# Mixer input norm: transposing raw tokens, running the K projection before the row scale is known, and applying the scale afterwards

A Trainium2 kernel in raw Bass, reviewed for correctness before it was run.

## The reference

~~~python
import math
import jax, jax.numpy as jnp
from jax import lax
import numpy as np
D_MODEL = 1024
BATCH = 1
SEQ = 256
DEPTH = 1
DEC_BATCH = 8
DEC_SEQ = 1
PAST_LEN = 2048
PAGE_SIZE = 128
MIX_W = D_MODEL
CONV_W = MIX_W // 2
CONV_GROUPS = 4
CONV_K = 3
RET_W = MIX_W // 2
RET_HEADS = 4
RET_HD = RET_W // RET_HEADS
RET_CHUNK = 128
ROPE_BASE = 10000.0
PROJ_W = 3 * CONV_W + 4 * RET_W
N_EXPERTS = 32
TOP_K = 4
D_FF = D_MODEL
SWIGLU_LIMIT = 7.0
SWIGLU_ALPHA = 1.702
EXPERT_BLOCK = 128
RMS_EPS = 1e-6
GN_EPS = 1e-5
kernel_name = "hymba_conv_retention_moe_step"
def rmsnorm(x, g):
    xf = x.astype(jnp.float32)
    y = xf * lax.rsqrt(jnp.mean(xf * xf, axis=-1, keepdims=True) + RMS_EPS)
    return (y * g.astype(jnp.float32)).astype(x.dtype)
def rotary(x, positions):
    half = x.shape[-1] // 2
    inv = ROPE_BASE ** (-jnp.arange(half, dtype=jnp.float32) / half)
    ang = positions.astype(jnp.float32)[:, None] * inv[None, :]
    cos, sin = jnp.cos(ang), jnp.sin(ang)
    x1, x2 = x[..., :half], x[..., half:]
    return jnp.concatenate([x1 * cos - x2 * sin, x1 * sin + x2 * cos], axis=-1)
def retention_chunk(S, q, k, v, log_gamma):
    c = q.shape[2]
    pos = jnp.arange(c, dtype=jnp.float32)
    diff = pos[:, None] - pos[None, :]
    causal = diff >= 0
    lg = log_gamma[:, None, None]
    decay = jnp.where(causal, jnp.exp(lg * jnp.where(causal, diff, 0.0)), 0.0)
    scores = jnp.einsum('bhqd,bhkd->bhqk', q, k) * decay[None]
    inner = jnp.einsum('bhqk,bhkd->bhqd', scores, v)
    xi = jnp.exp(log_gamma[:, None] * (pos[None, :] + 1.0))
    cross = jnp.einsum('bhqd,bhde->bhqe', q * xi[None, :, :, None], S)
    zeta = jnp.exp(log_gamma[:, None] * (c - 1.0 - pos[None, :]))
    S_new = jnp.exp(log_gamma * c)[None, :, None, None] * S + jnp.einsum(
        'bhkd,bhke->bhde', k * zeta[None, :, :, None], v)
    return S_new, inner + cross
def retention(q, k, v, S0, log_gamma):
    B, H, L, hd = q.shape
    c = min(RET_CHUNK, L)
    n = L // c
    def to_chunks(t):
        return t.reshape(B, H, n, c, hd).transpose(2, 0, 1, 3, 4)
    S, o = lax.scan(lambda s, qkv: retention_chunk(s, qkv[0], qkv[1], qkv[2], log_gamma),
                    S0, (to_chunks(q), to_chunks(k), to_chunks(v)))
    o = o.transpose(1, 2, 0, 3, 4).reshape(B, H, L, hd)
    return o, S
def token_mixer(xn, pos_offset, conv_state, ret_state, w_in, conv_w, ret_norm, w_out):
    B, L, _ = xn.shape
    proj = xn @ w_in
    cuts = [CONV_W, 2 * CONV_W, 3 * CONV_W, 3 * CONV_W + RET_W,
            3 * CONV_W + 2 * RET_W, 3 * CONV_W + 3 * RET_W]
    xc, gb, gc, q, k, v, g = jnp.split(proj, cuts, axis=-1)
    u = gc * xc
    buf = jnp.concatenate([conv_state.astype(u.dtype), u], axis=1)
    conv_out = sum(conv_w[j] * buf[:, j:j + L] for j in range(CONV_K))
    a_out = gb * conv_out
    new_conv = buf[:, L:]
    positions = pos_offset + jnp.arange(L, dtype=jnp.int32)
    def heads(t):
        return t.astype(jnp.float32).reshape(B, L, RET_HEADS, RET_HD).transpose(0, 2, 1, 3)
    qh = rotary(heads(q), positions)
    kh = rotary(heads(k), positions) * (RET_HD ** -0.5)
    vh = heads(v)
    log_gamma = jnp.log(1.0 - 2.0 ** (-5.0 - jnp.arange(RET_HEADS, dtype=jnp.float32)))
    o, new_ret = retention(qh, kh, vh, ret_state.astype(jnp.float32), log_gamma)
    mu = jnp.mean(o, axis=-1, keepdims=True)
    var = jnp.mean((o - mu) ** 2, axis=-1, keepdims=True)
    o = (o - mu) * lax.rsqrt(var + GN_EPS)
    o = o * ret_norm.astype(jnp.float32).reshape(RET_HEADS, RET_HD)[None, :, None, :]
    o = o.transpose(0, 2, 1, 3).reshape(B, L, RET_W).astype(xn.dtype)
    r_out = jax.nn.silu(g) * o
    y = jnp.concatenate([a_out, r_out], axis=-1) @ w_out
    return y, new_conv, new_ret
def moe(xn, w_router, b_router, w_up, b_up, w_down, b_down):
    Bt, L, D = xn.shape
    x = xn.reshape(-1, D)
    T = x.shape[0]
    logits = (x @ w_router + b_router).astype(jnp.float32)
    top_vals, top_idx = lax.top_k(logits, TOP_K)
    gates = jax.nn.softmax(top_vals, axis=-1).astype(x.dtype)
    N = T * TOP_K
    flat_e = top_idx.reshape(-1).astype(jnp.int32)
    order = jnp.argsort(flat_e).astype(jnp.int32)
    sorted_e = flat_e[order]
    counts = jnp.bincount(flat_e, length=N_EXPERTS).astype(jnp.int32)
    padded = (counts + EXPERT_BLOCK - 1) // EXPERT_BLOCK * EXPERT_BLOCK
    start = jnp.cumsum(counts) - counts
    pend = jnp.cumsum(padded)
    pstart = pend - padded
    dest = pstart[sorted_e] + (jnp.arange(N, dtype=jnp.int32) - start[sorted_e])
    n_blocks = -(-N // EXPERT_BLOCK) + N_EXPERTS
    R = n_blocks * EXPERT_BLOCK
    row_token = jnp.full((R,), T, jnp.int32).at[dest].set(order // TOP_K)
    x_pad = jnp.concatenate([x, jnp.zeros((1, D), x.dtype)], axis=0)
    x_rows = x_pad[row_token].reshape(n_blocks, EXPERT_BLOCK, D)
    block_e = jnp.clip(jnp.searchsorted(pend, jnp.arange(n_blocks, dtype=jnp.int32) * EXPERT_BLOCK,
                                        side='right'), 0, N_EXPERTS - 1)
    def expert_block(args):
        xb, e = args
        h = xb @ w_up[e] + b_up[e]
        h_glu = jnp.minimum(h[:, :D_FF], SWIGLU_LIMIT)
        h_lin = jnp.clip(h[:, D_FF:], -SWIGLU_LIMIT, SWIGLU_LIMIT)
        act = h_glu * jax.nn.sigmoid(SWIGLU_ALPHA * h_glu) * (h_lin + 1.0)
        return act @ w_down[e] + b_down[e]
    y_rows = lax.map(expert_block, (x_rows, block_e)).reshape(R, D)
    dest_of_assign = jnp.zeros((N,), jnp.int32).at[order].set(dest)
    y_assign = y_rows[dest_of_assign].reshape(T, TOP_K, D)
    y = jnp.einsum('tk,tkd->td', gates, y_assign)
    return y.reshape(Bt, L, D)
def decoder_layer(x, pos_offset, conv_state, ret_state, norm_mix, w_in, conv_w, ret_norm,
                  w_out, norm_ffn, w_router, b_router, w_up, b_up, w_down, b_down):
    mix, new_conv, new_ret = token_mixer(rmsnorm(x, norm_mix), pos_offset, conv_state, ret_state,
                                         w_in, conv_w, ret_norm, w_out)
    h = x + mix
    h = h + moe(rmsnorm(h, norm_ffn), w_router, b_router, w_up, b_up, w_down, b_down)
    return h, new_conv, new_ret
def setup_inputs(seed: int = 0) -> dict:
    key = jax.random.key(seed)
    ks = jax.random.split(key, 20)
    f32 = jnp.float32
    nrm = lambda k, s, sc: jax.random.normal(k, s, f32) * sc
    return {
        "x_prompt": nrm(ks[0], (BATCH, SEQ, D_MODEL), 1.0),
        "x_sample": nrm(ks[1], (DEC_BATCH, DEC_SEQ, D_MODEL), 1.0),
        "state_conv": nrm(ks[2], (DEPTH, DEC_BATCH, CONV_K - 1, CONV_W), 1.0),
        "state_ret": nrm(ks[3], (DEPTH, DEC_BATCH, RET_HEADS, RET_HD, RET_HD), 0.5),
        "norm_mix": 1.0 + nrm(ks[4], (DEPTH, D_MODEL), 0.02),
        "w_in": nrm(ks[5], (DEPTH, D_MODEL, PROJ_W), D_MODEL ** -0.5),
        "conv_w": nrm(ks[6], (DEPTH, CONV_K, CONV_W), CONV_K ** -0.5),
        "ret_norm": 1.0 + nrm(ks[7], (DEPTH, RET_W), 0.02),
        "w_out": nrm(ks[8], (DEPTH, MIX_W, D_MODEL), MIX_W ** -0.5),
        "norm_ffn": 1.0 + nrm(ks[9], (DEPTH, D_MODEL), 0.02),
        "w_router": nrm(ks[10], (DEPTH, D_MODEL, N_EXPERTS), D_MODEL ** -0.5),
        "b_router": nrm(ks[11], (DEPTH, N_EXPERTS), 0.01),
        "w_up": nrm(ks[12], (DEPTH, N_EXPERTS, D_MODEL, 2 * D_FF), D_MODEL ** -0.5),
        "b_up": nrm(ks[13], (DEPTH, N_EXPERTS, 2 * D_FF), 0.01),
        "w_down": nrm(ks[14], (DEPTH, N_EXPERTS, D_FF, D_MODEL), D_FF ** -0.5),
        "b_down": nrm(ks[15], (DEPTH, N_EXPERTS, D_MODEL), 0.01),
        "norm_final": 1.0 + nrm(ks[16], (D_MODEL,), 0.02),
    }
def reference(x_prompt, x_sample, state_conv, state_ret, norm_mix, w_in, conv_w, ret_norm,
              w_out, norm_ffn, w_router, b_router, w_up, b_up, w_down, b_down, norm_final):
    hp, hs = x_prompt, x_sample
    conv_p, ret_p, conv_s, ret_s = [], [], [], []
    for l in range(DEPTH):
        params = (norm_mix[l], w_in[l], conv_w[l], ret_norm[l], w_out[l], norm_ffn[l],
                  w_router[l], b_router[l], w_up[l], b_up[l], w_down[l], b_down[l])
        zero_conv = jnp.zeros((hp.shape[0], CONV_K - 1, CONV_W), hp.dtype)
        zero_ret = jnp.zeros((hp.shape[0], RET_HEADS, RET_HD, RET_HD), jnp.float32)
        hp, cp, rp = decoder_layer(hp, 0, zero_conv, zero_ret, *params)
        hs, cs, rs = decoder_layer(hs, PAST_LEN, state_conv[l], state_ret[l], *params)
        conv_p.append(cp); ret_p.append(rp); conv_s.append(cs); ret_s.append(rs)
    y_prompt = rmsnorm(hp, norm_final)
    y_sample = rmsnorm(hs, norm_final)
    return (y_prompt, y_sample, jnp.stack(conv_p), jnp.stack(ret_p), jnp.stack(conv_s), jnp.stack(ret_s))
_drawn_inputs = setup_inputs
def setup_inputs(seed=0):
    import zlib
    import numpy as np
    out = dict(_drawn_inputs(seed))
    spreads = {}
    factors = {'ret_norm': 4.154, 'b_router': 2.799, 'b_up': 8.0, 'b_down': 22.117, 'norm_final': 8.176}
    for name, (base, spread) in spreads.items():
        noise = np.random.default_rng([zlib.crc32(name.encode()), seed]).standard_normal(out[name].shape)
        drawn = base * np.exp(spread * noise) if base else spread * noise
        out[name] = __import__('jax').numpy.asarray(drawn.astype(out[name].dtype))
    for name, factor in factors.items():
        out[name] = (out[name] * factor).astype(out[name].dtype)
    return out
~~~

## The kernel before

This version passed the check below.

Parts that the change does not touch are left out, as marked.

~~~python
from contextlib import ExitStack
import concourse.bass as bass
from concourse import mybir
F32 = mybir.dt.float32
BF16 = mybir.dt.bfloat16
I32 = mybir.dt.int32
U32 = mybir.dt.uint32
ALU = mybir.AluOpType
ACT = mybir.ActivationFunctionType
AX = mybir.AxisListType
P = 128
D = 1024
SEQ = 256
NS = 8
T = SEQ + NS
CT = 3
CONV_W = 512
HEADS = 4
HD = 128
CHUNK = 128
PROJ = 7 * 512
E = 32
TOP = 4
FF = 1024
KT = D // P
CAP = 64
OVER = -(-T // CAP)
LIMIT = 7.0
ALPHA = 1.702
RMS_EPS = 1e-6
GN_EPS = 1e-5
W = 256
UC = 4
DC = 2
CPR = UC + DC
FIRST = CPR
RING = 9
HALVES = 10
TOK = [(0, 128), (128, 128), (256, NS)]
FIRST_IN = (2, 0, 1)
XC, GB, GC, Q, K, V, G = range(7)
ORDER = [K, Q, V, GC, XC, G, GB]
def hybrid_layer(nc, x_prompt, x_sample, state_conv, state_ret, norm_mix, w_in, conv_w, ret_norm, w_out,
# ... lines 44 to 49 left out
    with ExitStack() as top:
        def make(ctx):
            def sb(name, shape, dt=F32):
                return ctx.enter_context(nc.sbuf_tensor(name, shape, dt))
            return sb
        def sem(name):
            return top.enter_context(nc.semaphore(name))
# ... lines 57 to 78 left out
        bank = top.enter_context(nc.psum_tensor("bank", [P, 8, 512], F32))
# ... lines 80 to 104 left out
        with ExitStack() as ph:
# ... lines 106 to 133 left out
            u_s = lay(6560, HEADS, NS)
            small = lay(6704, 16)
            state = ring_a[:, 5, :].rearrange("p (d e) -> p d e", e=HD)
            outer = ring_a[:, 4, :].rearrange("p (d e) -> p d e", e=HD)
            sample32 = h_tok[0:HEADS * NS, 0, 0:3 * HD].rearrange("p (a d) -> p a d", a=3)
            k_part = h_tok[:, 1, 0:32]
            q_part = h_tok[:, 1, 32:64]
            v_part = h_tok[:, 1, 64:64 + HD]
            o_part = h_tok[:, 1, 192:192 + HD]
            scores = h_tok[:, 2, :].rearrange("p (c h n) -> p c h n", c=2, h=HEADS)
            q_xi = h_tok[:, 0, 512:1024].rearrange("p (h n) -> p h n", h=HEADS)
            state1 = h_tok[:, 1, 512:1024].rearrange("p (h n) -> p h n", h=HEADS)
            g_pairs = k_tok[0:4, 0, 0:2, :].rearrange("p h e -> p (h e)")
            nc_t = lay(6592, HEADS, 2 + NS)
            nc_rows = shared[0:2 + NS, 0:CONV_W]
            b_rt = lay(6720, E)
            UPPER, MEAN, ONES, DECAY = 0, 1, 2, 3
            HTS, COUNT, BUP = 4, 7, (7, 2)
            PART, LOGIT, RANK = (1, 1, 1), (0, 0, 7), (4, 4, 5)
            HT0, HT1 = (5, 7), (5, 0, 2)
            C1 = (3, 6)
            stack = lay(6432, E)
            parts = [lay(3808 + 128 * c, TOK[c][1]) for c in range(CT)]
            wo_slot = [ring_b[:, pair, at:at + 2 * FF].rearrange("p (k w) -> p k w", k=4)
                       for pair in (0, 2) for at in (0, 2 * FF)]
            decay = square[:, DECAY:DECAY + HEADS, :]
            x_in = [sem(f"x_in{c}") for c in range(CT)]
            const_in = sem("const_in")
            ident_in = sem("ident_in")
            rows_in = sem("rows_in")
            misc_in = sem("misc_in")
            state_in = sem("state_in")
            win = [sem(f"win{s}") for s in range(2)]
            v_chain = sem("v_chain")
            g_chain = sem("g_chain")
            ssq_done = sem("ssq_done")
            x_scaled = sem("x_scaled")
            rows_t = sem("rows_t")
            vec_ready = sem("vec_ready")
            norm_in = sem("norm_in")
            norm_psum = sem("norm_psum")
            norm_ready = sem("norm_ready")
            xt_psum1 = sem("xt_psum1")
            xt_act = sem("xt_act")
            xt_dve = sem("xt_dve")
            proj_psum = sem("proj_psum")
            proj_out = sem("proj_out")
            rotated = sem("rotated")
            part_lg = sem("part_lg")
            kv_tok_psum = sem("kv_tok_psum")
            kv_tok = sem("kv_tok")
            s_tok_psum = sem("s_tok_psum")
            s_tok = sem("s_tok")
            s_packed = sem("s_packed")
            sc_psum = sem("sc_psum")
            sc_ready = sem("sc_ready")
# ... lines 190 to 242 left out
            ONEH = CT * TOP * E
# ... lines 244 to 246 left out
            BU = (64, 96)
# ... lines 248 to 255 left out
            XT = [[bank[:, 4 + 2 * c + half, :].rearrange("p (k t) -> p k t", k=4) for half in range(2)] for c in range(2)]
# ... lines 257 to 319 left out
            w_in_v = w_in[0].rearrange("(k p) n -> p k n", p=P)
            def mix_src(j):
                at = ORDER[j // 2] * 512 + j % 2 * W
                return w_in_v[:, :, at:at + W]
# ... lines 324 to 335 left out
            H, Y, X, HT, C = 0, 2, 3, 4, 6
            YL, CL = (Y, H), (C, HT)
            SUMS = CT * (E + 1)
            LAST = E * CPR
            BIAS = 20
            FOLD = 26
# ... lines 342 to 350 left out
            def greatest_load(eng):
                eng.wait_ge(counted, 1)
                return eng.value_load(most[0:1, 0:1], min_val=0, max_val=T)
            def each_overflow(eng, greatest, body, at_round=None, after=None):
                k = eng.alloc_register(f"rounds_{eng.engine.name}")
                eng.reg_mov(k, 0)
# ... lines 357 to 360 left out
                        with eng.Fori(0, E) as e:
                            count = eng.value_load(counts[0:1, bass.ds(e, 1)], min_val=0, max_val=T)
                            with eng.If(count > r * CAP):
                                body(e, eng.snap(k, min_val=0, max_val=E * OVER))
                                eng.reg_add(k, k, 1)
                    if after is not None:
                        after(eng.snap(k, min_val=0, max_val=E * OVER))
                return eng.snap(k, min_val=0, max_val=E * OVER)
            @block.sync
            def _(sp):
                sp.dma_start(x_tok[:, 0, :], x_prompt[0, 0:P]).then_inc(x_in[0], 16)
                sp.dma_start(x_tok[:, 1, :], x_prompt[0, P:SEQ]).then_inc(x_in[1], 16)
                sp.dma_start(rows[8:12, :], ret_norm.rearrange("a (k p) -> (a k) p", p=P)).then_inc(rows_in, 16)
                sp.dma_start(rows[12:24, :], conv_w[0].rearrange("j (m p) -> (j m) p", p=P)).then_inc(rows_in, 16)
                sp.dma_start(rows[24:88, :], state_conv[0].rearrange("b j (m p) -> (b j m) p", p=P)).then_inc(rows_in, 16)
                sp.dma_start(rows[88:96, :], norm_ffn.rearrange("a (k p) -> (a k) p", p=P)).then_inc(rows_in, 16)
                sp.dma_start(g_pairs, norm_ffn[0].rearrange("(c n) -> c n", c=4)).then_inc(rows_in, 16)
                sp.dma_start(w_ring[:, 0], mix_src(0)).then_inc(win[0], 16)
                sp.dma_start(square[:], c_square[:, 1:8, :]).then_inc(const_in, 16)
                sp.dma_start(rope[:], c_rope).then_inc(const_in, 16)
                sp.dma_start(xi[:], c_xi[:, 0:HEADS, :]).then_inc(const_in, 16)
                sp.dma_start(zeta[:], c_xi[:, HEADS, 0:HEADS]).then_inc(const_in, 16)
                sp.dma_start(route[:], c_route).then_inc(const_in, 16)
                sp.dma_start(w_ring[:, 1], mix_src(1)).then_inc(win[1], 16)
                sp.dma_start(slots[:], c_slots).then_inc(slots_in, 16)
                sp.dma_start(state, state_ret[0].rearrange("b h (x d) e -> (b h x) d e", x=4)).then_inc(state_in, 16)
                sp.dma_start(w_rt[:], w_router[0].rearrange("(k p) e -> p k e", p=P)).then_inc(misc_in, 16)
                sp.dma_start(b_rt[:], b_router.partition_broadcast(P)[:, 0, :]).then_inc(misc_in, 16)
                for half, p0 in enumerate(BU):
                    sp.dma_start(x_tok[p0:p0 + E, 2, :], b_up[0, :, half * FF:(half + 1) * FF]).then_inc(bu_in, 16)
                sp.dma_start(conv_sample[0, :, 0, :], state_conv[0, :, 1, :]).then_inc(out_done, 16)
                for j in range(2, 2 * len(ORDER) + 4):
                    if j < 2 * len(ORDER):
                        sp.wait_ge(proj_psum, 2 * (j - 1))
                        sp.dma_start(w_ring[:, j % 2], mix_src(j)).then_inc(win[j % 2], 16)
                    else:
                        i = j - 2 * len(ORDER)
                        if i >= 2:
                            sp.wait_ge(proj_psum, 2 * (2 * len(ORDER) - 3 + i))
                        sp.dma_start(wo_slot[i], out_src(i)).then_inc(wo_in[i], 16)
                    if j >= 5:
# ... lines 402 to 451 left out
                for c in range(2):
                    sp.wait_ge(fin_ready, c + 1)
                    sp.wait_ge(fin_rows, c + 1)
                    sp.dma_start(y_prompt[0, c * P:(c + 1) * P, :], h_tok[:, c, :]).then_inc(stored, 16)
                sp.wait_ge(fin_ready, 3)
                sp.wait_ge(fin_rows, 3)
                sp.dma_start(y_sample.rearrange("b s d -> (b s) d"), h_tok[0:NS, 2, :]).then_inc(stored, 16)
                sp.wait_ge(stored, 48)
                sp.wait_ge(out_done, 16 * 3)
            @block.gpsimd
            def _(pool):
                pool.memset(minus_half[:], -0.5).then_inc(g_chain, 1)
                chain = [1]
                def root(out, in_, eps, n):
                    chain[0] += 1
                    pool.tensor_scalar(out, in_, eps, None, ALU.add).then_inc(g_chain, 1)
                    pool.wait_ge(g_chain, chain[0])
                    return pool.tensor_tensor(out, out, minus_half[0:n].broadcast_to(list(out.shape)), ALU.pow)
                def scale(summed, at):
                    for i, c in enumerate(FIRST_IN):
                        n = TOK[c][1]
                        pool.wait_ge(summed, i + 1)
                        root(small[0:n, at + 3 + c:at + 4 + c], small[0:n, at + c:at + c + 1], RMS_EPS, n).then_inc(scale_ready, 1)
                scale(ssq_done, 0)
                pool.memset(xn_s[:], 0.0).then_inc(xn_zero, 1)
                def summed_squares(out, a, b):
                    chain[0] += 1
                    pool.tensor_tensor(small[:, out:out + 1], small[:, a:a + 1], small[:, b:b + 1], ALU.add).then_inc(g_chain, 1)
                    pool.wait_ge(g_chain, chain[0])
                pool.wait_ge(ssq2, 2)
                summed_squares(9, 6, 9)
                root(small[:, 9:10], small[:, 9:10], RMS_EPS, P).then_inc(scale_ready, 1)
                pool.wait_ge(ssq2, 3)
                root(small[0:NS, 11:12], small[0:NS, 8:9], RMS_EPS, NS).then_inc(scale_ready, 1)
                pool.wait_ge(ssq2, 5)
                summed_squares(7, 7, 12)
                chain[0] += 1
                pool.tensor_scalar(small[:, 7:8], small[:, 7:8], RMS_EPS, None, ALU.add).then_inc(g_chain, 1)
                pool.wait_ge(g_chain, chain[0])
                pool.wait_ge(ssq2, 6)
                summed_squares(10, 7, 13)
                pool.tensor_tensor(small[:, 10:11], small[:, 10:11], minus_half[:], ALU.pow).then_inc(scale_ready, 1)
                pool.wait_ge(late_in, 32)
                for c in range(CT):
                    pool.wait_ge(comb_added, CT * (E - 1) + c + 1)
                    n = TOK[c][1]
                    pool.tensor_tensor(weighted[c], h_tok[0:n, c, 0:512], g_fin[0:n, 0:512],
                                       ALU.mult).then_inc(fin_weighted, 1)
                def last_root(c0, c1, i):
                    pool.wait_ge(fin_ssq, c1)
                    pool.tensor_tensor(st[:, 6 + c0:6 + c1], st[:, c0:c1], st[:, 3 + c0:3 + c1], ALU.add).then_inc(fin_chain, 1)
                    pool.wait_ge(fin_chain, i + 1)
                    pool.tensor_tensor(st[:, 6 + c0:6 + c1], st[:, 6 + c0:6 + c1],
                                       minus_half[:].broadcast_to([P, c1 - c0]), ALU.pow).then_inc(fin_scale, 1)
                pool.wait_ge(fin_eps, 1)
                last_root(0, 1, 0)
                last_root(1, CT, 1)
            @block.tensor
            def _(pe):
                def turn(out, in_, n):
                    return pe.transpose(out, in_, ident[0:n, 0:n])
                pe.wait_ge(ident_in, 16)
                pe.wait_ge(norm_in, 16)
                turn(bank[:, 2, 0:8], rows[0:8, :], 8).then_inc(norm_psum, 1)
                for i, c in enumerate(FIRST_IN):
                    n = TOK[c][1]
                    pe.wait_ge(x_scaled, i + 1)
                    for half in range(2):
                        for k in range(4 * half, 4 * half + 4):
                            mm = turn(XT[c][half][:, k % 4, 0:n], h_tok[0:n, c, k * P:(k + 1) * P], n)
                        mm.then_inc(xt_psum1, 1)
                def project(j):
                    for m in range(4):
                        i = 4 * j + m
                        slot = i // 2 % 2
                        if m % 2 == 0:
                            pe.wait_ge(win[slot], 16 * (i // 4 + 1))
                        if 4 <= i < 20:
                            pe.wait_ge(proj_out, i - 3)
                        elif 20 <= i < 24:
                            pe.wait_ge(xc_used, i - 19)
                        elif i >= 24:
                            pe.wait_ge(proj_out, i - 7)
                        for k in range(KT):
                            if i == 0 and k == 0:
                                pe.wait_ge(xt_act, 1)
                                pe.wait_ge(xt_dve, 2)
                            if i == 0 and k == 4:
                                pe.wait_ge(xt_act, 2)
                                pe.wait_ge(xt_dve, 3)
                            mm = pe.matmul(bank[:, i % 4, 0:T], w_ring[:, slot, k, m % 2 * P:(m % 2 + 1) * P],
                                           xnt[:, k, :], start=(k == 0), stop=(k == KT - 1))
                        mm.then_inc(proj_psum, 1)
                        yield
                def run(j):
                    for _ in project(j):
                        pass
                run(0)
                pe.wait_ge(rows_in, 16 * 5)
                pe.wait_ge(norm_in, 16)
                turn(bank[:, 7, 0:96], rows[0:96, :], 96)
                for pair in range(2):
                    mm = turn(bank[:, 7, 96 + 4 * pair:100 + 4 * pair], g_pairs[:, pair:2 * P - 1 + pair:2], 4)
                mm.then_inc(rows_t, 1)
                pe.wait_ge(const_in, 16 * 5)
                run(1)
                run(2)
                pe.wait_ge(rotated, 1)
                pe.wait_ge(proj_out, 12)
                pe.wait_ge(rotated, 2)
                pe.wait_ge(s_packed, 3)
# ... lines 563 to 600 left out
                pe.matmul(bank[:, 4, 0:HEADS * NS], o_part, route[:, E + CT:E + CT + HEADS * NS],
                          start=True, stop=True).then_inc(os_psum, 1)
                last = project(6)
                next(last)
                pe.wait_ge(ncv_ready, 1)
                pe.wait_ge(o_ready, 3)
                for h in range(HEADS):
                    pe.matmul(bank[:, 4 + h, 0:T], square[:, MEAN, :], tmp[:, h, :],
                              start=True, stop=True).then_inc(gn_psum, 1)
                next(last)
                for h in range(HEADS):
                    pe.wait_ge(dev_ready, h + 1)
                    pe.matmul(bank[:, 4 + h, 0:T], square[:, MEAN, :], vt[:, h, :],
                              start=True, stop=True).then_inc(gn_psum, 1)
                next(last)
                pe.wait_ge(std_ready, 1)
# ... lines 617 to 998 left out
                        up(n, 2 * j + 1, part(j, 1)).then_inc(mm_done, 1)
                    turn_h(n)
                    pe.wait_ge(act_ready, n + 1)
                    for i in range(DC):
                        pe.wait_ge(landed[UC + i], k * 16 + landings(UC + i) + 16)
                        down(2 * i, part(UC + i, 0))
                        down(2 * i + 1, part(UC + i, 1)).then_inc(mm_done, 1)
                    for c in range(CT):
                        combine(n, c)
                each_overflow(pe, greatest_load(pe), overflow)
            @block.scalar
            def _(act):
                act.dma_start(x_tok[0:NS, 2, :], x_sample.rearrange("b s d -> (b s) d")).then_inc(x_in[2], 16)
                act.dma_start(ident[:], c_square[:, 0, :]).then_inc(ident_in, 16)
                act.dma_start(rows[0:8, :], norm_mix.rearrange("a (k p) -> (a k) p", p=P)).then_inc(norm_in, 16)
                for i, c in enumerate(FIRST_IN):
                    n = TOK[c][1]
                    act.wait_ge(x_in[c], 16)
                    if i:
                        act.wait_ge(ssq_done, i)
                    nc.scalar.activation(junk[0:n], x_tok[0:n, c, :].rearrange("p (a b) -> p a b", a=4), ACT.Square,
                                         scale=D ** -0.5, accum_out=small[0:n, c:c + 1]).then_inc(ssq_done, 1)
                act.wait_ge(norm_psum, 1)
                nc.scalar.activation(vec[:, 0:8], bank[:, 2, 0:8], ACT.Copy).then_inc(norm_ready, 1)
                act.wait_ge(norm_ready, 1)
                for half in range(2):
                    act.wait_ge(xt_psum1, 3 + half)
                    for k in range(4 * half, 4 * half + 4):
                        ins = nc.scalar.activation(xnt[:, k, 0:P], XT[0][half][:, k % 4, :], ACT.Copy, scale=vec[:, k:k + 1])
                    ins.then_inc(xt_act, 1)
                def out(j, dst, fn=ACT.Copy):
                    for m in range(4):
                        act.wait_ge(proj_psum, 4 * j + m + 1)
                        nc.scalar.activation(dst[:, m, :], bank[:, m, 0:T], fn).then_inc(proj_out, 1)
                out(0, kr)
                act.wait_ge(rows_t, 1)
                nc.scalar.activation(vec[:, 96:104].rearrange("p (c k) -> p k c", k=2),
                                     bank[:, 7, 96:104].rearrange("p (k c) -> p k c", k=2), ACT.Copy)
                nc.scalar.activation(vec[:, 8:96], bank[:, 7, 8:96], ACT.Copy).then_inc(vec_ready, 1)
                out(1, qr)
                out(2, vt)
                act.wait_ge(s_tok_psum, 1)
                nc.scalar.activation(sample32, bank[0:HEADS * NS, 7, 0:3 * HD].rearrange("p (a d) -> p a d", a=3),
                                     ACT.Copy).then_inc(s_tok, 1)
                act.wait_ge(s_tok, 1)
                act.dma_start(k_part, sample32[:, 0, :].rearrange("p (x d) -> p x d", x=4)).then_inc(parts_in, 16)
                act.dma_start(v_part, sample32[:, 2:3, :].broadcast_to([HEADS * NS, 4, HD])).then_inc(parts_in, 16)
                act.dma_start(q_part, sample32[:, 1, :].rearrange("p (x d) -> p x d", x=4)).then_inc(parts_in, 16)
                for b, dst in ((0, k_tok), (1, k_tok), (2, v_tok), (3, v_tok)):
                    act.wait_ge(kv_tok_psum, b + 1)
                    for h in range(HEADS):
                        ins = nc.scalar.activation(dst[:, b % 2, h, :], bank[:, 4 + b, h * HD:(h + 1) * HD], ACT.Copy,
                                                   scale=zeta[:, h:h + 1] if b < 2 else 1.0)
                    ins.then_inc(kv_tok, 1)
                out(3, mix_in[:, 0:4])
                act.wait_ge(rotated, 3)
                for c in range(2):
                    act.wait_ge(o_psum, c + 1)
                    nc.scalar.activation(tmp[:, :, c * P:(c + 1) * P],
                                         bank[:, 4 + c, :].rearrange("p (h n) -> p h n", h=HEADS),
                                         ACT.Copy).then_inc(o_ready, 1)
                for m in range(4):
                    act.wait_ge(proj_psum, 4 * 5 + m + 1)
                    nc.scalar.activation(sg[:, m, :], bank[:, m, 0:T], ACT.Silu).then_inc(proj_out, 1)
                act.wait_ge(eps_ready, 2)
                for h in range(HEADS):
                    act.wait_ge(gn_psum, HEADS + h + 1)
                    nc.scalar.activation(vt[:, h, :], bank[:, 4 + h, 0:T], ACT.Sqrt,
                                         bias=small[:, 14:15]).then_inc(std_ready, 1)
                act.wait_ge(ncv_psum, 1)
                nc.scalar.activation(nc_rows, bank[0:2 + NS, 4, :], ACT.Copy).then_inc(ncv_rows, 1)
                def square_rows(c, a, b, into):
                    rows = TOK[c][1]
                    nc.scalar.activation(sg_flat[0:rows, 1024 - (b - a):1024], h_tok[0:rows, c, a:b], ACT.Square,
                                         scale=D ** -0.5, accum_out=small[0:rows, into:into + 1]).then_inc(ssq2, 1)
                def keep_turned(dst, b):
                    m = dst.shape[1]
                    nc.scalar.activation(dst, bank[:, b, 0:m * P].rearrange("p (k t) -> p k t", k=m),
                                         ACT.Copy).then_inc(ht_act, 1)
                def normalize(i, c, dst):
                    n = TOK[c][1]
                    act.wait_ge(scale_ready, CT + i + 1)
                    nc.scalar.activation(dst, h_tok[0:n, c, :], ACT.Copy,
                                         scale=small[0:n, 9 + c:10 + c]).then_inc(xn_ready, 1)
                def first(i, c, src):
                    act.wait_ge(xn_ready, i + 1)
                    nc.scalar.activation(piece(c, 0), src, ACT.Copy).then_inc(first_piece, 1)
                act.wait_ge(h0_ready, 1)
                square_rows(0, 0, 512, 6)
# ... lines 1088 to 1090 left out
                for g in range(4):
                    nc.scalar.activation(hs_part[32 * g:32 * g + NS, :], bank[32 * g:32 * g + NS, 4, 0:2 * P],
                                         ACT.Copy).then_inc(hs_copied, 1)
                act.wait_ge(h0_ready, 2)
                act.wait_ge(ssq2, 1)
# ... lines 1096 to 1104 left out
                nc.scalar.activation(h_t[2], bank[:, HTS, 0:KT * NS].rearrange("p (k t) -> p k t", k=KT),
                                     ACT.Copy).then_inc(ht_act, 1)
                act.wait_ge(h1_ready, 1)
                act.wait_ge(ssq2, 3)
# ... lines 1109 to 1111 left out
                act.wait_ge(rest_ready, 1)
                nc.scalar.activation(piece(0, 1), xa, ACT.Copy).then_inc(second, 1)
                normalize(1, 2, xn2)
                act.wait_ge(h1_ready, 2)
# ... lines 1116 to 1122 left out
                act.wait_ge(part_lg, 5)
                nc.scalar.activation(parts[1], bank[:, PART[1], 0:P], ACT.Copy).then_inc(part_lg, 1)
                act.wait_ge(out_done, 16 * 3)
                normalize(2, 1, xn1)
# ... lines 1127 to 1150 left out
                def spread_out(n):
# ... lines 1152 to 1154 left out
                    nc.scalar.activation(spread[:, n % 2 if isinstance(n, int) else 0, 0:T], bank[:, X, 0:T],
                                         ACT.Copy).then_inc(spread_copied, 1)
                def h_out(n):
                    act.wait_ge(mm_done, ups_done(n))
                    if not (isinstance(n, int) and n == 0):
                        act.wait_ge(ht_psum, n)
                    for b in range(2):
                        nc.scalar.activation(h_rows[:, b * 512:(b + 1) * 512], bank[:, H + b, :],
                                             ACT.Copy).then_inc(h_copied, 1)
                def sigmoid(n):
                    act.wait_ge(clamped, n + 1)
                    if not (isinstance(n, int) and n == 0):
                        act.wait_ge(act_ready, n)
                    nc.scalar.activation(sig[:], hb[:, 0], ACT.Sigmoid, scale=ALPHA).then_inc(sig_ready, 1)
                def y_out(n):
                    act.wait_ge(mm_done, downs_done(n))
                    if not (isinstance(n, int) and n == 0):
                        act.wait_ge(comb_psum, CT * n if isinstance(n, int) else CT + CT * n)
                    nc.scalar.activation(y_rows[:], bank[:, Y, :], ACT.Copy).then_inc(y_copied, 1)
                def y_out_last(p):
                    act.wait_ge(mm_done, place["d", E - 1, p] + 1)
                    if p == 0:
                        act.wait_ge(comb_psum, CT * (E - 1))
                    nc.scalar.activation(y_rows[:, p * 256:(p + 1) * 256], bank[:, YL[p], 0:256],
                                         ACT.Copy).then_inc(y_copied, 1)
                def square_part(p, c, done):
                    n = TOK[c][1]
# ... lines 1182 to 1184 left out
                for n in range(E):
# ... lines 1186 to 1191 left out
                    if n == 0:
                        act.wait_ge(gt_psum, 1)
                        nc.scalar.activation(gt[:], bank[0:E, C, 0:T], ACT.Copy).then_inc(gt_ready, 1)
                    else:
                        spread_out(n - 1)
# ... lines 1197 to 1233 left out
                for c in range(CT):
# ... lines 1235 to 1237 left out
                    nc.scalar.activation(h_tok[0:n, c, 0:512], weighted[c], ACT.Copy,
                                         scale=st[0:n, 6 + c:7 + c]).then_inc(fin_rows, 1)
            @block.vector
            def _(dve):
                chain = [0]
                def link(ins):
                    chain[0] += 1
                    ins.then_inc(v_chain, 1)
                    dve.wait_ge(v_chain, chain[0])
                tt, ts, stt = nc.vector.tensor_tensor, nc.vector.tensor_scalar, nc.vector.scalar_tensor_tensor
                nc.vector.memset(small[:, 6:14], 0.0).then_inc(eps_ready, 1)
                nc.vector.memset(small[:, 14:15], GN_EPS).then_inc(eps_ready, 1)
                for i, c in enumerate(FIRST_IN):
                    n = TOK[c][1]
                    dve.wait_ge(scale_ready, i + 1)
                    ts(h_tok[0:n, c, :], x_tok[0:n, c, :], small[0:n, 3 + c:4 + c], None, ALU.mult).then_inc(x_scaled, 1)
                def weigh_norm(out, in_, k0, k1, n, count):
                    dve.wait_ge(xt_psum1, count)
                    tt(out, in_, vec[:, k0:k1].rearrange("p (k a) -> p k a", a=1).broadcast_to([P, k1 - k0, n]),
                       ALU.mult).then_inc(xt_dve, 1)
                dve.wait_ge(norm_ready, 1)
                weigh_norm(xnt[:, :, SEQ:T], bank[:, 3, 0:KT * NS].rearrange("p (k t) -> p k t", k=KT), 0, KT, NS, 2)
                for half in range(2):
                    weigh_norm(xnt[:, 4 * half:4 * half + 4, P:SEQ], XT[1][half], 4 * half, 4 * half + 4, P, 5 + half)
                dve.wait_ge(const_in, 16 * 5)
                dve.wait_ge(vec_ready, 1)
                dve.wait_ge(misc_in, 32)
                for k in range(KT):
                    ins = ts(w_rt[:, k, :], w_rt[:, k, :], vec[:, 88 + k:89 + k], None, ALU.mult)
                ins.then_inc(w_rt_ready, 1)
                dve.wait_ge(ident_in, 16)
                nc.vector.tensor_reduce(stack, ident[:].rearrange("p (g e) -> p e g", e=E), AX.X, ALU.add).then_inc(w_rt_ready, 1)
                def rotate(t, scaled):
                    cos = rope[:, 0:1, :].broadcast_to([P, HEADS, T])
                    sin = rope[:, 1:2, :].broadcast_to([P, HEADS, T])
                    tt(tmp[0:64], t[64:128], sin[64:128], ALU.mult).then_inc(v_chain, 1)
                    link(tt(tmp[64:128], t[0:64], sin[0:64], ALU.mult))
                    link(tt(t[:, :, :], t[:, :, :], cos, ALU.mult))
                    if scaled:
                        link(tt(t[:, :, :], t[:, :, :], tmp[:, :, :], ALU.add))
                        ts(t[:, :, :], t[:, :, :], HD ** -0.5, None, ALU.mult).then_inc(rotated, 1)
                        dve.wait_ge(rotated, 1)
                    else:
                        tt(t[:, :, :], t[:, :, :], tmp[:, :, :], ALU.add).then_inc(rotated, 1)
                        dve.wait_ge(rotated, 2)
                dve.wait_ge(proj_out, 4)
                chain[0] += 1
                rotate(kr, True)
                dve.wait_ge(proj_out, 8)
                chain[0] += 1
                rotate(qr, False)
                tt(q_xi, qr[:, :, CHUNK:2 * CHUNK], xi[:], ALU.mult).then_inc(rotated, 1)
                link(nc.vector.memset(u_pad[:, :, 0:2], 0.0))
                dve.wait_ge(proj_out, 12)
                for a, src in enumerate((kr, qr, vt)):
                    nc.vector.tensor_copy(packed[:, a, :].rearrange("p (b h) -> p h b", h=HEADS),
                                          src[:, :, SEQ:T]).then_inc(s_packed, 1)
                every = [P, HD // 4, HD]
                dve.wait_ge(parts_in, 48)
# ... lines 1297 to 1312 left out
                for m in range(4):
                    dve.wait_ge(proj_out, 16)
                    dve.wait_ge(proj_psum, 16 + m + 1)
                    tt(u_pad[:, m, 2:SEQ + 2], mix_in[:, m, 0:SEQ], bank[:, m, 0:SEQ], ALU.mult).then_inc(v_chain, 1)
                    tt(u_s[:, m, :], mix_in[:, m, SEQ:T], bank[:, m, SEQ:T], ALU.mult).then_inc(xc_used, 1)
                chain[0] += 4
                dve.wait_ge(v_chain, chain[0])
                dve.wait_ge(xc_used, 4)
                dve.wait_ge(kv_psum, 1)
                nc.vector.tensor_copy(state1, bank[:, 6, :].rearrange("p (h n) -> p h n", h=HEADS)).then_inc(s1_ready, 1)
                nc.vector.tensor_copy(nc_t[:, :, 0:2], u_pad[:, :, SEQ:SEQ + 2])
                nc.vector.tensor_copy(nc_t[:, :, 2:2 + NS], u_s[:]).then_inc(ncv_ready, 1)
                dve.wait_ge(o_psum, 2)
                dve.wait_ge(s1_ready, 1)
                for h in range(HEADS):
                    ins = stt(out=state1[:, h, :], in0=state1[:, h, :], scalar=float(gammas[h][1]),
                              in1=bank[:, 7, h * P:(h + 1) * P], op0=ALU.mult, op1=ALU.add)
                ins.then_inc(s2_ready, 1)
                cw = lambda j, m: vec[:, 12 + j * 4 + m:13 + j * 4 + m]
                past = vec[:, 24:88].rearrange("p (b j m) -> p j m b", b=NS, j=2)
                def tap(j):
                    for m in range(4):
                        if j == 0:
                            ts(mix_in[:, m, 0:SEQ], u_pad[:, m, 0:SEQ], cw(0, m), None, ALU.mult).then_inc(v_chain, 1)
                            ts(mix_in[:, m, SEQ:T], past[:, 0, m, :], cw(0, m), None, ALU.mult).then_inc(v_chain, 1)
                            continue
                        stt(out=mix_in[:, m, 0:SEQ], in0=u_pad[:, m, j:j + SEQ], scalar=cw(j, m),
                            in1=mix_in[:, m, 0:SEQ], op0=ALU.mult, op1=ALU.add).then_inc(v_chain, 1)
                        src = past[:, 1, m, :] if j == 1 else u_s[:, m, :]
                        stt(out=mix_in[:, m, SEQ:T], in0=src, scalar=cw(j, m), in1=mix_in[:, m, SEQ:T],
# ... lines 1343 to 1348 left out
                nc.vector.tensor_copy(tmp[:, :, SEQ:T], bank[:, 4, 0:HEADS * NS].rearrange("p (b h) -> p h b", h=HEADS)
                                      ).then_inc(o_ready, 1)
                dve.wait_ge(proj_out, 20)
                for h in range(HEADS):
                    ts(sg[:, h, :], sg[:, h, :], vec[:, 8 + h:9 + h], None, ALU.mult).then_inc(v_chain, 1)
                chain[0] += HEADS
                dve.wait_ge(v_chain, chain[0])
# ... lines 1356 to 1606 left out
def shape_constants():
# ... lines 1608 to 1636 left out
    slots = np.tile(np.arange(P, dtype=f) % CAP + 1, (P, 1))
    gammas = [(float(np.exp(lg[h])), float(np.exp(lg[h] * f(CHUNK)))) for h in range(HEADS)]
    return {"c_square": sq, "c_rope": rope, "c_xi": xi, "c_route": route, "c_slots": slots}, gammas
_INS = ["x_prompt", "x_sample", "state_conv", "state_ret", "norm_mix", "w_in", "conv_w", "ret_norm", "w_out",
        "norm_ffn", "w_router", "b_router", "w_up", "b_up", "w_down", "b_down", "norm_final"]
_OUTS = [(1, SEQ, D), (NS, 1, D), (1, 1, 2, CONV_W), (1, 1, HEADS, HD, HD), (1, NS, 2, CONV_W),
         (1, NS, HEADS, HD, HD)]
def build(nc, inputs):
# ... lines 1645 to 1647 left out
    for name, a in [(n, inputs[n]) for n in _INS] + list(consts.items()):
        a = np.ascontiguousarray(a)
        arrays[f"in_{name}"] = a
        args.append(nc.dram_tensor(f"in_{name}", a.shape, mybir.dt.from_np(a.dtype), kind="ExternalInput").ap())
    outs = [nc.dram_tensor(f"out_{i}", shape, F32, kind="ExternalOutput").ap() for i, shape in enumerate(_OUTS)]
# ... lines 1653 to 1662 left out
~~~

## The change

The change takes the RMS row scale off the path to the first matmul. PE transposes `x_tok` as soon as it lands, DVE applies only the `norm_mix` weight into `x_raw`, and the K projection runs on that unscaled input. Meanwhile the row scales are put on a diagonal and spread over all partitions by a matmul with ones, giving `rstd_row`. DVE then builds `xnt` for the other projections and scales the K result while evacuating it from PSUM. The first weight chunk is also loaded in two halves, earlier in the queue, so that PE can start sooner.

~~~diff
--- before.py
+++ after.py
@@ -142,8 +142,12 @@
             o_part = h_tok[:, 1, 192:192 + HD]
             scores = h_tok[:, 2, :].rearrange("p (c h n) -> p c h n", c=2, h=HEADS)
             q_xi = h_tok[:, 0, 512:1024].rearrange("p (h n) -> p h n", h=HEADS)
             state1 = h_tok[:, 1, 512:1024].rearrange("p (h n) -> p h n", h=HEADS)
+            x_raw = mix_in
+            rstd_row = h_tok[:, 0, 0:T]
+            diag = h_tok[:, 1, 0:T]
+            ones = h_tok[:, 1, 512:512 + P]
             g_pairs = k_tok[0:4, 0, 0:2, :].rearrange("p h e -> p (h e)")
             nc_t = lay(6592, HEADS, 2 + NS)
             nc_rows = shared[0:2 + NS, 0:CONV_W]
             b_rt = lay(6720, E)
@@ -166,16 +170,16 @@
             win = [sem(f"win{s}") for s in range(2)]
             v_chain = sem("v_chain")
             g_chain = sem("g_chain")
             ssq_done = sem("ssq_done")
-            x_scaled = sem("x_scaled")
+            diag_ready = sem("diag_ready")
             rows_t = sem("rows_t")
             vec_ready = sem("vec_ready")
             norm_in = sem("norm_in")
-            norm_psum = sem("norm_psum")
-            norm_ready = sem("norm_ready")
+            norm_turned = sem("norm_turned")
             xt_psum1 = sem("xt_psum1")
-            xt_act = sem("xt_act")
+            win_half = sem("win_half")
+            rstd_spread = sem("rstd_spread")
             xt_dve = sem("xt_dve")
             proj_psum = sem("proj_psum")
             proj_out = sem("proj_out")
             rotated = sem("rotated")
@@ -369,14 +373,15 @@
             @block.sync
             def _(sp):
                 sp.dma_start(x_tok[:, 0, :], x_prompt[0, 0:P]).then_inc(x_in[0], 16)
                 sp.dma_start(x_tok[:, 1, :], x_prompt[0, P:SEQ]).then_inc(x_in[1], 16)
+                sp.dma_start(w_ring[:, 0, 0:4], mix_src(0)[:, 0:4]).then_inc(win_half, 16)
+                sp.dma_start(w_ring[:, 0, 4:8], mix_src(0)[:, 4:8]).then_inc(win[0], 16)
                 sp.dma_start(rows[8:12, :], ret_norm.rearrange("a (k p) -> (a k) p", p=P)).then_inc(rows_in, 16)
                 sp.dma_start(rows[12:24, :], conv_w[0].rearrange("j (m p) -> (j m) p", p=P)).then_inc(rows_in, 16)
                 sp.dma_start(rows[24:88, :], state_conv[0].rearrange("b j (m p) -> (b j m) p", p=P)).then_inc(rows_in, 16)
                 sp.dma_start(rows[88:96, :], norm_ffn.rearrange("a (k p) -> (a k) p", p=P)).then_inc(rows_in, 16)
                 sp.dma_start(g_pairs, norm_ffn[0].rearrange("(c n) -> c n", c=4)).then_inc(rows_in, 16)
-                sp.dma_start(w_ring[:, 0], mix_src(0)).then_inc(win[0], 16)
                 sp.dma_start(square[:], c_square[:, 1:8, :]).then_inc(const_in, 16)
                 sp.dma_start(rope[:], c_rope).then_inc(const_in, 16)
                 sp.dma_start(xi[:], c_xi[:, 0:HEADS, :]).then_inc(const_in, 16)
                 sp.dma_start(zeta[:], c_xi[:, HEADS, 0:HEADS]).then_inc(const_in, 16)
@@ -472,8 +477,9 @@
                         n = TOK[c][1]
                         pool.wait_ge(summed, i + 1)
                         root(small[0:n, at + 3 + c:at + 4 + c], small[0:n, at + c:at + c + 1], RMS_EPS, n).then_inc(scale_ready, 1)
                 scale(ssq_done, 0)
+                pool.wait_ge(xt_dve, 5)
                 pool.memset(xn_s[:], 0.0).then_inc(xn_zero, 1)
                 def summed_squares(out, a, b):
                     chain[0] += 1
                     pool.tensor_tensor(small[:, out:out + 1], small[:, a:a + 1], small[:, b:b + 1], ALU.add).then_inc(g_chain, 1)
@@ -511,43 +517,55 @@
                 def turn(out, in_, n):
                     return pe.transpose(out, in_, ident[0:n, 0:n])
                 pe.wait_ge(ident_in, 16)
                 pe.wait_ge(norm_in, 16)
-                turn(bank[:, 2, 0:8], rows[0:8, :], 8).then_inc(norm_psum, 1)
+                turn(bank[:, 2, 0:8], rows[0:8, :], 8).then_inc(norm_turned, 1)
                 for i, c in enumerate(FIRST_IN):
                     n = TOK[c][1]
-                    pe.wait_ge(x_scaled, i + 1)
+                    pe.wait_ge(x_in[c], 16)
                     for half in range(2):
                         for k in range(4 * half, 4 * half + 4):
-                            mm = turn(XT[c][half][:, k % 4, 0:n], h_tok[0:n, c, k * P:(k + 1) * P], n)
+                            mm = turn(XT[c][half][:, k % 4, 0:n], x_tok[0:n, c, k * P:(k + 1) * P], n)
                         mm.then_inc(xt_psum1, 1)
                 def project(j):
                     for m in range(4):
                         i = 4 * j + m
                         slot = i // 2 % 2
-                        if m % 2 == 0:
+                        if i == 0:
+                            pe.wait_ge(win_half, 16)
+                        elif m % 2 == 0:
                             pe.wait_ge(win[slot], 16 * (i // 4 + 1))
+                        if i == 4:
+                            pe.wait_ge(xt_dve, 6)
                         if 4 <= i < 20:
                             pe.wait_ge(proj_out, i - 3)
                         elif 20 <= i < 24:
                             pe.wait_ge(xc_used, i - 19)
                         elif i >= 24:
                             pe.wait_ge(proj_out, i - 7)
                         for k in range(KT):
                             if i == 0 and k == 0:
-                                pe.wait_ge(xt_act, 1)
-                                pe.wait_ge(xt_dve, 2)
+                                pe.wait_ge(xt_dve, 4)
                             if i == 0 and k == 4:
-                                pe.wait_ge(xt_act, 2)
-                                pe.wait_ge(xt_dve, 3)
+                                pe.wait_ge(win[0], 16)
+                                pe.wait_ge(xt_dve, 5)
                             mm = pe.matmul(bank[:, i % 4, 0:T], w_ring[:, slot, k, m % 2 * P:(m % 2 + 1) * P],
-                                           xnt[:, k, :], start=(k == 0), stop=(k == KT - 1))
+                                           xnt[:, k, :] if j else x_raw[:, k, :], start=(k == 0), stop=(k == KT - 1))
                         mm.then_inc(proj_psum, 1)
                         yield
                 def run(j):
                     for _ in project(j):
                         pass
-                run(0)
+                first = project(0)
+                next(first)
+                pe.wait_ge(eps_ready, 3)
+                for i, c in enumerate(FIRST_IN):
+                    t0, n = TOK[c]
+                    pe.wait_ge(diag_ready, i + 1)
+                    mm = pe.matmul(bank[:, 4, t0:t0 + n], ones[0:n, :], diag[0:n, t0:t0 + n], start=True, stop=True)
+                mm.then_inc(rstd_spread, 1)
+                for _ in range(3):
+                    next(first)
                 pe.wait_ge(rows_in, 16 * 5)
                 pe.wait_ge(norm_in, 16)
                 turn(bank[:, 7, 0:96], rows[0:96, :], 96)
                 for pair in range(2):
@@ -1007,31 +1025,24 @@
                         combine(n, c)
                 each_overflow(pe, greatest_load(pe), overflow)
             @block.scalar
             def _(act):
-                act.dma_start(x_tok[0:NS, 2, :], x_sample.rearrange("b s d -> (b s) d")).then_inc(x_in[2], 16)
                 act.dma_start(ident[:], c_square[:, 0, :]).then_inc(ident_in, 16)
                 act.dma_start(rows[0:8, :], norm_mix.rearrange("a (k p) -> (a k) p", p=P)).then_inc(norm_in, 16)
+                act.dma_start(x_tok[0:NS, 2, :], x_sample.rearrange("b s d -> (b s) d")).then_inc(x_in[2], 16)
                 for i, c in enumerate(FIRST_IN):
                     n = TOK[c][1]
                     act.wait_ge(x_in[c], 16)
                     if i:
                         act.wait_ge(ssq_done, i)
                     nc.scalar.activation(junk[0:n], x_tok[0:n, c, :].rearrange("p (a b) -> p a b", a=4), ACT.Square,
                                          scale=D ** -0.5, accum_out=small[0:n, c:c + 1]).then_inc(ssq_done, 1)
-                act.wait_ge(norm_psum, 1)
-                nc.scalar.activation(vec[:, 0:8], bank[:, 2, 0:8], ACT.Copy).then_inc(norm_ready, 1)
-                act.wait_ge(norm_ready, 1)
-                for half in range(2):
-                    act.wait_ge(xt_psum1, 3 + half)
-                    for k in range(4 * half, 4 * half + 4):
-                        ins = nc.scalar.activation(xnt[:, k, 0:P], XT[0][half][:, k % 4, :], ACT.Copy, scale=vec[:, k:k + 1])
-                    ins.then_inc(xt_act, 1)
+                act.wait_ge(rstd_spread, 1)
+                nc.scalar.activation(rstd_row, bank[:, 4, 0:T], ACT.Copy).then_inc(rstd_spread, 1)
                 def out(j, dst, fn=ACT.Copy):
                     for m in range(4):
                         act.wait_ge(proj_psum, 4 * j + m + 1)
                         nc.scalar.activation(dst[:, m, :], bank[:, m, 0:T], fn).then_inc(proj_out, 1)
-                out(0, kr)
                 act.wait_ge(rows_t, 1)
                 nc.scalar.activation(vec[:, 96:104].rearrange("p (c k) -> p k c", k=2),
                                      bank[:, 7, 96:104].rearrange("p (k c) -> p k c", k=2), ACT.Copy)
                 nc.scalar.activation(vec[:, 8:96], bank[:, 7, 8:96], ACT.Copy).then_inc(vec_ready, 1)
@@ -1246,20 +1257,33 @@
                     dve.wait_ge(v_chain, chain[0])
                 tt, ts, stt = nc.vector.tensor_tensor, nc.vector.tensor_scalar, nc.vector.scalar_tensor_tensor
                 nc.vector.memset(small[:, 6:14], 0.0).then_inc(eps_ready, 1)
                 nc.vector.memset(small[:, 14:15], GN_EPS).then_inc(eps_ready, 1)
-                for i, c in enumerate(FIRST_IN):
-                    n = TOK[c][1]
-                    dve.wait_ge(scale_ready, i + 1)
-                    ts(h_tok[0:n, c, :], x_tok[0:n, c, :], small[0:n, 3 + c:4 + c], None, ALU.mult).then_inc(x_scaled, 1)
+                nc.vector.memset(ones, 1.0).then_inc(eps_ready, 1)
+                dve.wait_ge(norm_turned, 1)
+                nc.vector.tensor_copy(vec[:, 0:8], bank[:, 2, 0:8]).then_inc(norm_turned, 1)
                 def weigh_norm(out, in_, k0, k1, n, count):
                     dve.wait_ge(xt_psum1, count)
                     tt(out, in_, vec[:, k0:k1].rearrange("p (k a) -> p k a", a=1).broadcast_to([P, k1 - k0, n]),
                        ALU.mult).then_inc(xt_dve, 1)
-                dve.wait_ge(norm_ready, 1)
-                weigh_norm(xnt[:, :, SEQ:T], bank[:, 3, 0:KT * NS].rearrange("p (k t) -> p k t", k=KT), 0, KT, NS, 2)
-                for half in range(2):
-                    weigh_norm(xnt[:, 4 * half:4 * half + 4, P:SEQ], XT[1][half], 4 * half, 4 * half + 4, P, 5 + half)
+                dve.wait_ge(norm_turned, 2)
+                weigh_norm(x_raw[:, :, SEQ:T], bank[:, 3, 0:KT * NS].rearrange("p (k t) -> p k t", k=KT), 0, KT, NS, 2)
+                for c in range(2):
+                    for half in range(2):
+                        weigh_norm(x_raw[:, 4 * half:4 * half + 4, c * P:(c + 1) * P], XT[c][half], 4 * half, 4 * half + 4, P,
+                                   3 + 2 * c + half)
+                dve.wait_ge(ident_in, 16)
+                for i, c in enumerate(FIRST_IN):
+                    t0, n = TOK[c]
+                    dve.wait_ge(scale_ready, i + 1)
+                    ts(diag[0:n, t0:t0 + n], ident[0:n, 0:n], small[0:n, 3 + c:4 + c], None, ALU.mult).then_inc(diag_ready, 1)
+                dve.wait_ge(rstd_spread, 2)
+                dve.wait_ge(xt_dve, 5)
+                tt(xnt[:], x_raw[:], rstd_row.rearrange("p (a t) -> p a t", a=1).broadcast_to([P, KT, T]),
+                   ALU.mult).then_inc(xt_dve, 1)
+                for m in range(4):
+                    dve.wait_ge(proj_psum, m + 1)
+                    tt(kr[:, m, :], bank[:, m, 0:T], rstd_row, ALU.mult).then_inc(proj_out, 1)
                 dve.wait_ge(const_in, 16 * 5)
                 dve.wait_ge(vec_ready, 1)
                 dve.wait_ge(misc_in, 32)
                 for k in range(KT):
~~~

## The check

The check is the build for the chip, then a run in the instruction-level simulator with its race detector on. The run must end, and the outputs must be finite and agree with the reference within bounds. The ways it can end:

A. it passes
B. a data race: two accesses to the same memory (SBUF, PSUM or DRAM) that nothing orders, a PSUM bank conflict among them
C. a semaphore race: a wait that different increments can meet, or an increment or clear that is not ordered with a wait and can change what the wait sees
D. deadlock or hang: instructions wait on each other for ever, whether the build finds the cycle, the simulator stops, or the run times out
E. NaN or inf turns up in an output or on the way
F. wrong values: finite, but they differ from the reference by more than the check allows
G. a read of memory that was never written or still holds another tile's data, or an access out of bounds
H. the build refuses the kernel: no space, an operand or instruction that the hardware rules do not allow, or a check of the builder such as low-precision accumulation
I. the chip stops the program with an error

## The review, before the run

**Algebra.** The row scale commutes with the K projection. `ones[0:n].T @ diag` gives each token's scale on all 128 partitions. Each diagonal block is written in full by `ts(diag[0:n, t0:t0+n], ...)`, so PE reads nothing unwritten. The three `start=True` matmuls into bank 4 use disjoint columns and accumulate nothing. By the Trainium skill's PSUM page, `first_mm` clears bits and leaves data. Safe.

**First matmul's inputs.** `xt_dve` counts sample, c0 half 0, c0 half 1, c1 half 0, c1 half 1. Contraction steps 0–3 need counts 1, 2 and 4, and PE waits for 4. Steps 4–7 need 5, and PE waits for 5. Safe.

**Weights.** `win_half` covers `0:4` and `win[0]` at 16 covers `4:8`. Chunk 2 brings `win[0]` to 32, which i=4 waits for. Its DMA waits for `proj_psum` 2. Safe.

**Banks 2, 3, 4–7.** Their DVE readers finish before `xt_dve` 5, which PE has seen. ACT reads bank 4, then `rstd_spread` 2, DVE's `xnt`, `xt_dve` 6 and PE's i=4 follow in order. Safe.

**Reuse of `h_tok`.** `sample32`, `k_part` and `state1` overwrite `rstd_row`, `diag` and `ones` only after PE work that waits for `s_packed` or comes later. Safe.

**Reuse of `mix_in`.** ACT writes it in `out(3, ...)`, after PE has seen `xt_dve` 6. Safe, unless the hidden `junk` or `xn_s` overlaps it. `weigh_norm` does not wait for `ssq_done`, so an overlap with `junk` would be a data race.

**Deadlock.** Pool's new wait for `xt_dve` 5 needs only transposes and DVE work that do not wait on the memset. PE, ACT and DVE pass `diag_ready` and `rstd_spread` in an acyclic order. None found.

**`norm_turned`, `rstd_spread`, `eps_ready`.** The first two have two writers, but the second writer waits for the first. The third has one writer. Safe.

**`proj_out`: least trust.** Every visible increment used to come from ACT, in order. Now the first four come from DVE, `tt(kr[:, m, :], bank[:, m, 0:T], rstd_row, ALU.mult).then_inc(proj_out, 1)`, and the next ones from ACT in `out(1, qr)`. Call them D0–D3 and A0–A3.

- PE's i=4 waits for `proj_out` 1, which is D0. `xt_dve` 6 comes before D0 in DVE's stream and says nothing about D1–D3.
- When i=4 finishes, `proj_psum` reaches 5. A0 waits only for that.
- ACT's other waits here are `rstd_spread` 1 and `rows_t` 1, both from PE. Neither depends on D1–D3.
- PE's i=5 waits for `proj_out` 2, meaning D1 has released bank 1. D0 plus A0 also makes 2.

With D1 late, i=5 could overwrite bank 1 while DVE still reads it. The waits for 3 and 4 at i=6 and i=7 have the same weakness, and so does DVE's `dve.wait_ge(proj_out, 4)` before `rotate(kr, True)`.

Timing hides this. Each D is one pass over 264 elements, while i=4 is eight fp32 matmuls of 264 columns, so D1–D3 should land before A0 and values should be right. A check of semaphore order does not rely on durations: two engines increment one counter unordered, and intermediate values are waited on. `o_ready` also mixes ACT and DVE, but its visible wait is for the total of 3. The old code kept `xt_act` and `xt_dve` apart. A separate semaphore for DVE's K evacuation, or an ACT wait for `proj_out` 4 before `out(1, qr)`, would close it.

**Operands.** The change's new DVE two-SBUF-input ops start on partition 0 on both sides. Dtypes appear to be fp32 throughout.

Chances: A 0.24, B 0.13, C 0.55, D 0.02, E 0.01, F 0.02, G 0.01, H 0.02, I 0.00.

Forecast: C.

## The result

The version failed with a semaphore race.

~~~text
SemaphoreRace: Activation (I-5119) increments semaphore 140:proj_out from 4 to 5 and is not ordered after PE (I-769)'s wait for it >= 2, which can be met by DVE (I-5939) (incremented it to 2) and also by this update: on hardware the wait may pass after either.
~~~

## The repair

A later version passed the same check. Against the failing version:

~~~diff
--- before.py
+++ after.py
@@ -1040,18 +1040,19 @@
                 nc.scalar.activation(rstd_row, bank[:, 4, 0:T], ACT.Copy).then_inc(rstd_spread, 1)
                 def out(j, dst, fn=ACT.Copy):
                     for m in range(4):
                         act.wait_ge(proj_psum, 4 * j + m + 1)
                         nc.scalar.activation(dst[:, m, :], bank[:, m, 0:T], fn).then_inc(proj_out, 1)
                 act.wait_ge(rows_t, 1)
                 nc.scalar.activation(vec[:, 96:104].rearrange("p (c k) -> p k c", k=2),
                                      bank[:, 7, 96:104].rearrange("p (k c) -> p k c", k=2), ACT.Copy)
                 nc.scalar.activation(vec[:, 8:96], bank[:, 7, 8:96], ACT.Copy).then_inc(vec_ready, 1)
+                act.wait_ge(proj_out, 4)
                 out(1, qr)
                 out(2, vt)
                 act.wait_ge(s_tok_psum, 1)
                 nc.scalar.activation(sample32, bank[0:HEADS * NS, 7, 0:3 * HD].rearrange("p (a d) -> p a d", a=3),
                                      ACT.Copy).then_inc(s_tok, 1)
                 act.wait_ge(s_tok, 1)
                 act.dma_start(k_part, sample32[:, 0, :].rearrange("p (x d) -> p x d", x=4)).then_inc(parts_in, 16)
                 act.dma_start(v_part, sample32[:, 2:3, :].broadcast_to([HEADS * NS, 4, HD])).then_inc(parts_in, 16)
                 act.dma_start(q_part, sample32[:, 1, :].rearrange("p (x d) -> p x d", x=4)).then_inc(parts_in, 16)
~~~

## Why

**The fault.** The change moves the evacuation of the first projection from ACT to DVE but keeps the counter. The old `out(0, kr)` on ACT is gone. DVE now runs `tt(kr[:, m, :], bank[:, m, 0:T], rstd_row, ALU.mult).then_inc(proj_out, 1)` four times (D0 to D3). ACT then continues with `out(1, qr)` on the same `proj_out` (A0 to A3). In the printed lines, one in-order engine had made all these increments before. Now two do, and nothing orders A0 after D3.

**How the message arises.** PE reuses the four banks of the K projection for the next one. The wait `pe.wait_ge(proj_out, i - 3)` is for 1 at i=4 and for 2 at i=5. The wait for 2 is meant to say that D1 has finished reading bank 1.

A0 waits for `proj_psum` 5. PE makes that increment with the last matmul of i=4, which stands before the wait for 2 in PE's stream. ACT's earlier waits, `rstd_spread` and `rows_t`, do not involve D1 to D3 either. So A0 may come before or after PE's wait at i=5. D0 with D1 makes 2, and so does D0 with A0.

That is the tool's statement: ACT's increment is not ordered after PE's wait, which DVE can meet "and also by this update". "From 4 to 5" shows that in this run all four DVE increments had already come, so the objection is to missing order and not to a wrong result seen.

The wait for 1 at i=4 does not have this fault. A0 depends on i=4 itself, so A0 always comes after that wait. By the same reasoning the waits for 3 and 4 at i=6 and i=7, and DVE's `dve.wait_ge(proj_out, 4)`, are exposed. The tool names only the wait for 2.

**The repair.** One line, `act.wait_ge(proj_out, 4)` before `out(1, qr)`. Until A0, only DVE increments `proj_out` in the printed code, so ACT passes this wait only after D0 to D3. A0 then always makes 5. The values 1 to 4 are now made by DVE alone in its own order, and the values from 5 up to the end of ACT's following runs are made by ACT.

This cures the fault. PE's wait for 2 at i=5 now implies that D1 is done with bank 1, whatever the speed of the engines.

The new wait closes no cycle. DVE's four instructions need `proj_psum` up to 4, `xt_dve` 5 and `rstd_spread` 2. ACT supplied the last of these earlier in its stream, and PE supplies `proj_psum` 4 from the first projection. The repaired version passed.

The repair touches nothing else, so the passing run also stands for the rest of the change: the half-loaded first weight chunk, `rstd_row`, `x_raw` in `mix_in`, and Pool's wait for `xt_dve` 5.

**Not settled.** Whether the unordered wait would ever have passed on A0 in practice was not shown. A second semaphore for DVE's four evacuations would also separate the writers (not run).

## On a chip

It could do harm only if DVE fell far enough behind that A0 came before D3; if A0 came before D1, for example, PE could write bank 1 before DVE has read it or while DVE reads it. The Trainium skill's PSUM page says such an overlap in one bank and quadrant raises a collision error and mostly gives the reader wrong data. The run showed DVE's four increments first, so harm on a chip is a possibility resting on the code and that page, not something observed.

## The review in hindsight

The forecast was right, and the deciding step was to name the two writers and count what can make 2: "D0 plus A0 also makes 2." The review first established that A0 needs only `proj_psum` 5, which PE supplies after i=4 and before the wait at i=5. The tool's message has the same waiter, value and pair of updates.

It also kept the argument from timing apart from the argument from order. It expected the values to be right and the check to object. One of its two proposed cures, "an ACT wait for `proj_out` 4 before `out(1, qr)`", is the line of the repair.

The suspicion about an overlap of `mix_in` with `junk` or `xn_s` was left open because those layouts are not in the printed lines. The repaired version passed without touching them.

## What to carry to other kernels

When work moves from one engine to another, list every semaphore that it increments and check whether the old engine still increments the same one. With two unordered writers on one counter, a wait for an intermediate value may be met by other increments than those it is meant for. For each intermediate value, count which sets of increments can make it. Two cures to consider are a semaphore of its own for the moved work, with the waits on it changed to match, and a wait by the second writer for the first writer's last value before its own first increment; check either one again for order and for cycles. That the increments arrive in the expected order in one run does not establish order.
